# A change to a kernel

A Trainium2 kernel in raw Bass. Each change is traced through the code before it is run; then its result is given, and at the end why.

## The inputs

From the reference program:

~~~python
D_MODEL = 1024
BATCH = 1
SEQ = 256
DEPTH = 2
CHUNK = 64
Q_BLOCK = 128
HEAD_DIM = 64
ATTN_HEADS = D_MODEL // 128
CONV_GROUPS = D_MODEL // 256
HGRN_HEADS = D_MODEL // 256
CONV_WIDTH = 3
ATTN_W = ATTN_HEADS * HEAD_DIM
CONV_C = CONV_GROUPS * HEAD_DIM
HGRN_W = HGRN_HEADS * HEAD_DIM
D_MIX = ATTN_W + CONV_C + HGRN_W
IN_SIZES = (ATTN_W, ATTN_W, ATTN_W, ATTN_HEADS,
            CONV_C, CONV_C, CONV_C,
            HGRN_W, HGRN_W, HGRN_W, HGRN_W)
D_IN = sum(IN_SIZES)
IN_SPLITS = [int(v) for v in np.cumsum(IN_SIZES)[:-1]]
D_FF = (7 * D_MODEL) // 2
N_EXPERTS = 8
TOP_K = 2
N_DENSE = (DEPTH + 1) // 2
N_MOE = DEPTH // 2
EPS = 1e-6
FORGET_BIAS_MEAN = 3.0
MASK_VALUE = -1e30
MASK_LOG_DECAY = -1e4
TINY = 1e-30
GRID_W = 64
A_HEADS = 8
A_KV_HEADS = 2
A_GROUP = A_HEADS // A_KV_HEADS
A_HEAD_DIM = 64
AXIAL_THETA = 10000.0
B_HEADS = 8
B_QK_DIM = 32
B_V_DIM = 2 * B_QK_DIM
B_ROT_DIM = B_QK_DIM // 4
ROPE_THETA = 500000.0
C_HEADS = 8
C_Q_RANK = 384
def setup_inputs(seed=0):
    out = dict(first_inputs(seed))
    for name, value in second_inputs(seed + 1).items():
        if name != "x":
            out[name + "_2"] = value
    return out
def setup_inputs(seed=0):
    import zlib
    import numpy as np
    out = dict(_drawn_inputs(seed))
    spreads = {}
    factors = {'hgrn_lb_logits': 6.948,
     'moe_router_b': 4.407,
     'ln1_g_2': 6.103,
     'a_q_norm_2': 8.0,
     'a_k_norm_2': 8.0,
     'b_lambda_2': 5.302,
     'b_subln_2': 8.0,
     'c_q_norm_2': 8.0,
     'c_kv_norm_2': 8.0,
     'ln2_g_2': 3.248,
     'final_g_2': 2.739}
    for name, (base, spread) in spreads.items():
        noise = np.random.default_rng([zlib.crc32(name.encode()), seed]).standard_normal(out[name].shape)
        drawn = base * np.exp(spread * noise) if base else spread * noise
        out[name] = __import__('jax').numpy.asarray(drawn.astype(out[name].dtype))
    for name, factor in factors.items():
        out[name] = (out[name] * factor).astype(out[name].dtype)
    return out
~~~

## The kernel

This version passes the check below. Parts that the changes do not touch are left out, as marked.

~~~python
import itertools
from contextlib import ExitStack
import numpy as np
import concourse.bass as bass
from concourse import mybir
F32 = mybir.dt.float32
F32R = mybir.dt.float32r
ACT = mybir.ActivationFunctionType
ALU = mybir.AluOpType
AX = mybir.AxisListType.X
P = 128
S = 256
NT = S // P
D = 1024
DK = D // P
DEPTH = 2
HD = 64
NH = 8
LOW = 64
ND = LOW + NH
# ... lines 21 to 30 left out
LEVELS = 8
PB = 4
SUMS = 6
D_FF = 3584
G1 = D_FF // UC
NE = 8
# ... lines 37 to 39 left out
QW = NOPE + ROT
MIX1 = 17
MIX2 = 37
U_FIRST = 2 * MIX1 + 3 * G1
ROUNDS = S // P
GF = 512
GE = D_FF // GF
TG = P + 2 * NE
# ... lines 48 to 50 left out
U_MOE = PER_G * NG
U_SECOND = U_FIRST + U_MOE
U_ALL = U_SECOND + 2 * (MIX2 + 2 * G2)
MOE_ORDER = [0, 1, 2, 3]
# ... lines 55 to 60 left out
V2 = dict(ln1=(0, 8), ln2=(8, 16), aq=(16, 17), ak=(17, 18), bsub=(18, 19), cq=(19, 22),
          ckv=(22, 24), lam=(24, 152), lam_init=(152, 153))
# ... lines 63 to 69 stand in the diff
    def next(self, k=1):
        self.n += k
        return self.n
# ... lines 73 to 75 left out
    def next(self, sem, k=1):
        return self.of.setdefault(sem.name, Count()).next(k)
# ... lines 78 to 80 left out
    def __init__(self, pair, value, place, dst, keys=S, decay=None, less=None):
        self.pair, self.value, self.place, self.dst = pair, value, place, dst
# ... lines 83 to 88 left out
    def __init__(self, dst, tokens=False, scale=1.0, func=ACT.Copy, then=None, layer=None, wide=None, half_tanh=None):
        self.dst, self.tokens, self.scale, self.func = dst, tokens, scale, func
        self.then, self.layer, self.wide, self.half_tanh = then, layer, wide, half_tanh
def build(nc, io):
    ctx = ExitStack()
    with ctx:
        def sem(name):
            return ctx.enter_context(nc.semaphore(name))
        v1_loaded, small_loaded, tables_loaded, stored = (
            sem(n) for n in ("v1_loaded", "small_loaded", "tables_loaded", "out_stored"))
# ... lines 99 to 101 left out
        selectors_cast, consts_set, act_chain, dve_chain = sem("selectors_cast"), sem("consts_set"), sem("act_chain"), sem("dve_chain")
# ... lines 103 to 109 left out
        flogit_done, flogit_taken, softplus_done, lsf_ready, dcum_done, decay_taken, decay_rest = (
# ... lines 111 to 119 stand in the diff
        conv_ready, z_sigmoid, f_clipped, f_logged, decays_ready = (
# ... lines 121 to 157 left out
        top = (nc.sbuf_base + 63) // 64 * 64
        def at(name, shape, offset, dtype=F32):
            return nc.alloc_sbuf_tensor_at(name, shape, dtype, offset=offset)
# ... lines 161 to 168 left out
            def put(self, name, shape, dtype=F32):
                t = at(name, shape, self.top, dtype)
                self.top += rows(shape)
                return t
        base = Region(top)
# ... lines 174 to 184 left out
        hT = base.put("hT", [P, DK, S])
        at_hhi = base.top
        hhi = base.put("hhi", [P, DK, S], F32R)
        at_hlo = base.top
# ... lines 189 to 204 stand in the diff
        rcol = base.put("rcol", [P, 2 * NT])
        arena = base.top
        c1 = Region(arena)
        v1 = c1.put("v1", [P, DEPTH, V1N])
        PS = ctx.enter_context(nc.psum_tensor("PS", [P, 8, 512], F32))
        def banks(b, n):
            return PS[:, b:b + n, :].rearrange("p b c -> p (b c)")
        def pair(t, i):
            return t[:, 2 * i:2 * i + 2, :].rearrange("p t s -> p (t s)")
# ... lines 214 to 217 left out
        tri = c1.put("tri", [P, NT, S])
        future = c1.put("future", [P, 2, P], F32R)
        ident_r = c1.put("ident_r", [P, P], F32R)
        bsum = c1.put("bsum", [P, NT, LEVELS * P])
        lmask = c1.put("lmask", [P, LEVELS, P])
        onehot = c1.put("onehot", [ND, NH, P], F32R)
        lbw = c1.put("lbw", [P, DEPTH, S])
        lb = c1.put("lb", [P, S])
        om = c1.put("om", [P, S])
        yT = c1.put("yT", [P, DK, S])
# ... lines 228 to 245 left out
        ra = Region(rd.top)
# ... lines 247 to 253 stand in the diff
        assert r.top <= ra.top, (r.top, ra.top)
# ... lines 255 to 292 left out
        xg = at("xg", [P, DK, S], at_hlo)
        slots = small[:, 384:400]
# ... lines 295 to 302 stand in the diff
        sg = c2.put("sg", [P, 24, S])
        uhi.append(r.put("uhi2", [P, DK, S], F32R))
# ... lines 305 to 311 stand in the diff
        r = Region(soft)
# ... lines 313 to 317 left out
        cc = r.put("cc", [P, 6, S])
        vc = r.put("vc", [P, NT, 512])
        at_qk = r.top
        qa = r.put("qa", [P, 6, S])
# ... lines 322 to 350 left out
        def vec1(l, name):
            a, b = V1[name]
            return v1[:, l, a:b]
        def vec2(l, name):
            a, b = V2[name]
            return v2[:, l, a:b]
# ... lines 357 to 364 left out
        def fox_heads(l):
            jobs = []
            for t in range(NT):
                for c in range(2):
                    def head(i, c=c):
                        return 4 * c + SLOT[i]
                    def operands(i, t=t, head=head):
                        h = head(i)
                        lo = HD * (h % 2)
                        return (qkT[lo:lo + HD, h // 2, t * P:(t + 1) * P],
                                qkT[lo:lo + HD, 4 + h // 2, 0:(t + 1) * P])
                    jobs.append(Heads(
                        operands, keys=(t + 1) * P,
                        decay=lambda i, t=t, head=head: (onehot[:, head(i), :], nd[:, 0:(t + 1) * P]),
                        value=lambda i, b, head=head: vtok[:, b, head(i) * HD:(head(i) + 1) * HD],
                        place=lambda i: (HD * (SLOT[i] % 2), SLOT[i] // 2),
                        dst=yT[:, 2 * c:2 * c + 2, t * P:(t + 1) * P]))
            return jobs
# ... lines 383 to 423 left out
        def sync_program(sp):
            def load(s):
                if s >= RAW:
                    sp.wait_ge(lo_ready, s - RAW + 1)
                if U_FIRST <= s < U_SECOND:
                    src = io["wm"][MOE_ORDER[s - U_FIRST]]
                else:
                    src = io["ws"][s if s < U_FIRST else s - U_MOE]
                sp.dma_start(raw[s % RAW][:], src).then_inc(raw_landed[s % RAW], 16)
            load(0)
            sp.dma_start(v1[:], io["v1"]).then_inc(v1_loaded, 16)
            for j in range(DK // 2):
                sp.dma_start(xT[:, 2 * j:2 * j + 2, :], io["xT"][:, 2 * j:2 * j + 2, :]).then_inc(x_loaded[j], 16)
# ... lines 437 to 444 stand in the diff
                load(s)
# ... lines 446 to 456 left out
            for name in TABLES2:
                sp.dma_start(tables[name][:], io[name]).then_inc(tables_loaded, 16)
            for s in range(U_SECOND + RAW, U_ALL):
                load(s)
            for j in range(DK // 2):
                sp.wait_ge(h_scaled, 4 * 4 + j + 1)
                sp.dma_start(io["out"][:, 2 * j:2 * j + 2, :], hT[:, 2 * j:2 * j + 2, :]).then_inc(stored, 16)
            sp.wait_ge(stored, 16 * (DK // 2))
        def scalar_program(act):
# ... lines 466 to 468 left out
            def after(sem, k=1):
                act.wait_ge(sem, C.next(sem, k))
            def step(ins):
                ins.then_inc(act_chain, 1)
                act.wait_ge(act_chain, C.next(act_chain))
# ... lines 474 to 515 left out
            def out_of(bank, dst, scale=1.0, func=ACT.Copy, wide=None):
                act.wait_ge(unit_used, take())
                src = PS[:, bank, :] if wide is None else PS[:, bank, :].rearrange("p (t c) -> p t c", t=wide)
                act.activation(dst, src, func, scale=scale).then_inc(drained, 1)
                C.next(drained)
            def fill(n=1, bank=7):
                for _ in range(min(n, len(fillers))):
                    f = fillers.pop(0)
                    out_of(bank, f.dst, f.scale, f.func, f.wide)
            def split_ahead():
                return (fillers.pop(0), take()) if fillers else None
            def take_out(filled):
                if filled:
                    f, used = filled
                    act.wait_ge(unit_used, used)
                    src = PS[:, 7, :] if f.wide is None else PS[:, 7, :].rearrange("p (t c) -> p t c", t=f.wide)
                    if f.half_tanh is not None:
                        act.activation(f.half_tanh, src, ACT.Tanh, scale=0.5)
                    act.activation(f.dst, src, f.func, scale=f.scale).then_inc(drained, 1)
# ... lines 535 to 553 stand in the diff
                turns = list(itertools.accumulate(j.value is not None for j in jobs))
                k = 0
                for n in range(len(jobs) + 2):
                    filled = split_ahead() if n % fill_every == 0 else None
                    if n < len(halves) and halves[n][2] == 0:
                        take()
                    if early and n == len(jobs):
                        early()
                    if n < len(jobs):
                        j, pb, b, w = jobs[n], pbs[n % PB], 2 * (n % 2), jobs[n].keys
                        sp = PS[:, b:b + 2, :].rearrange("p b (h k) -> p b h k", h=2)
                        m, z = stat[:, n % PB, 0:4], stat[:, n % PB, 4:8]
                        if n >= PB:
                            act.wait_ge(turned, turned_before + 2 * turns[n - PB + (jobs[n - PB].value is None)])
                        after(max_ready)
                        for i in range(4):
                            ins = act.activation(pb[:, i, 0:w], sp[:, i // 2, i % 2, 0:w], ACT.Exp, bias=m[:, i:i + 1],
                                                 accum_out=z[:, i:i + 1])
                        ins.then_inc(exped, 1)
                    if n >= 2 and jobs[n - 2].value:
                        after(mixed)
                        act.activation(jobs[n - 2].dst, PS[:, 6, 0:2 * P].rearrange("p (t q) -> p t q", t=2),
                                       ACT.Copy).then_inc(mixed_out, 1)
                        C.next(mixed_out)
                    if 1 <= n <= len(jobs) and jobs[n - 1].value:
                        kb = jobs[n - 1].keys // P
                        tp = banks(4, 2).rearrange("p (h b q) -> p h b q", h=4, b=NT)
                        for two in (slice(0, 2), slice(2, 4)):
                            after(turned)
                            if k >= 2:
                                act.wait_ge(mixed, mixed_before + k - 1)
                            act.activation(pts[k % 2][:, two, 0:kb, :], tp[:, two, 0:kb, :],
                                           ACT.Copy).then_inc(pt_ready, 1)
                        k += 1
                    if ahead:
                        ahead(n)
                    take_out(filled)
                    if behind:
                        behind(n)
            def first_mixer(l):
# ... lines 594 to 609 left out
                act.activation(lf[:], lf[:], ACT.Ln).then_inc(f_logged, 1)
                act.activation(lf2[:], lf2[:], ACT.Ln).then_inc(f_logged, 1)
# ... lines 612 to 620 left out
                act.activation(a, e, ACT.Ln, bias=1.0).then_inc(softplus_done, 1)
# ... lines 622 to 624 left out
                act.activation(nd[0:NH, :], PS[0:NH, 4, 0:S], ACT.Copy, scale=-1.0).then_inc(decay_taken, 1)
                out_of(6, pair(qkT, 3))
                act.wait_ge(drained, C.now(drained))
# ... lines 628 to 636 stand in the diff
                act.activation(aX.rearrange("p (b s) -> p b s", b=2), PS[:, 0:2, 0:2 * P], ACT.Copy).then_inc(cross_taken, 1)
                out_of(7, flat(cc1))
                after(hgrn_done)
                act.activation(pair(yT, 3), PS[:, 5, :], ACT.Copy).then_inc(hgrn_taken, 1)
                fillers.extend(waiting_projections1(l))
                def split_y(j):
                    act.activation(yhi[:, 2 * j:2 * j + 2, :], yT[:, 2 * j:2 * j + 2, :], ACT.Copy).then_inc(y_hi, 1)
                def ahead(n):
                    if n == 0:
                        after(hgrn_taken)
# ... lines 647 to 656 stand in the diff
                        after(hn_applied)
                        after(y_gated)
                        split_y(3)
                attention(fox_heads(l), pb1, pt1, ahead=ahead, behind=behind)
# ... lines 661 to 667 stand in the diff
# ... lines 668 to 679 left out
            def out_to_router():
                gain = norm_gain(3)
# ... lines 682 to 789 left out
            def second_mixer(l):
# ... lines 791 to 797 left out
# ... lines 798 to 804 stand in the diff
                fill()
                fill()
                C.next(rope_done)
                attention(axial_heads(), pb2, pt2)
                fill(1, 4)
                fill()
# ... lines 811 to 823 stand in the diff
# ... lines 824 to 827 left out
                act.activation(hhi[:, 0:4, :], y2[:, 4:8, :], ACT.Copy).then_inc(y_hi, 1)
                for i in range(2):
                    act.wait_ge(unit_used, take())
                    act.activation(qc[0:NOPE, 4 * i:4 * i + 4, :],
                                   banks(2 * i, 2).rearrange("p (h s) -> p h s", s=S)[0:NOPE, :, :], ACT.Copy,
                                   scale=QW ** -0.5).then_inc(drained, 1)
# ... lines 834 to 903 left out
        def vector_program(dve):
# ... lines 905 to 907 left out
            def after(sem, k=1):
                dve.wait_ge(sem, C.next(sem, k))
            def step(ins):
                ins.then_inc(dve_chain, 1)
                dve.wait_ge(dve_chain, C.next(dve_chain))
# ... lines 913 to 945 left out
            def normed(i, split):
                gain = norm_gain(i)
                for j in range(DK // 2 + 1):
# ... lines 949 to 953 left out
                    if j and split:
                        ts = slice(2 * j - 2, 2 * j)
                        after(h_hi)
                        dve.tensor_tensor(hlo[:, ts, :], hT[:, ts, :], hhi[:, ts, :].bitcast(F32),
                                          ALU.subtract).then_inc(h_ready, 1)
# ... lines 959 to 963 left out
            def fill(n=1):
# ... lines 965 to 995 stand in the diff
                wide = lambda x: x[0:n, :].unsqueeze(1).to_broadcast([n, nt, S])
# ... lines 997 to 1002 left out
                dve.tensor_tensor(buf, out[0:n, 0:nt, :], wide(sin), ALU.mult).then_inc(rope_taken, 1)
# ... lines 1004 to 1008 left out
                dve.scalar_tensor_tensor(out=tmp, in0=turned_src, scalar=scale, in1=wide(tables["sinC"][QW:P, :]),
                                         op0=ALU.mult, op1=ALU.mult)
                dve.scalar_tensor_tensor(out=dst, in0=src, scalar=scale, in1=wide(tables["cosC"][NOPE:QW, :]),
                                         op0=ALU.mult, op1=ALU.mult).then_inc(rope_taken, 1)
# ... lines 1013 to 1016 left out
            def gate(n, jj, i, bank):
                dst = pair(mg, 2 * jj + i)
# ... lines 1019 to 1084 left out
            def levels(t, vs):
                for v in vs:
                    b = v % 2 * 2
                    after(level_done)
                    mask = lmask[:, v, :].unsqueeze(1).unsqueeze(1).to_broadcast([P, 2, 2, P])
                    dst = aT[:, t, :] if v == 0 else am
                    dve.tensor_tensor(dst.rearrange("p (b g s) -> p b g s", b=2, g=2),
                                      PS[:, b:b + 2, 0:2 * P].rearrange("p b (g s) -> p b g s", g=2), mask,
                                      ALU.mult).then_inc(level_masked, 1)
                    after(level_masked)
                    if v:
                        dve.tensor_tensor(aT[:, t, :], aT[:, t, :], am[:], ALU.add).then_inc(level_added, 1)
                        after(level_added)
# ... lines 1098 to 1105 left out
            def first_mixer(l):
# ... lines 1107 to 1109 left out
                used = take()
# ... lines 1111 to 1118 stand in the diff
                    dve.tensor_copy(onehot[:], onehot_in[:]).then_inc(selectors_cast, 1)
                    after(selectors_cast)
                    dve.tensor_tensor(lb[:], lbw[:, 1, :], lbw[:, 0, :], ALU.subtract).then_inc(lb_shifted, 1)
# ... lines 1122 to 1147 left out
                dve.scalar_tensor_tensor(out=lsf[:], in0=z, scalar=0.0, in1=a, op0=ALU.min,
                                         op1=ALU.subtract).then_inc(lsf_ready, 1)
# ... lines 1150 to 1153 left out
                dve.scalar_tensor_tensor(out=nd[LOW:ND, :], in0=PS[0:NH, 4, 0:S], scalar=-1.0,
                                         in1=nd[0:NH, :].bitcast(F32),
                                         op0=ALU.mult, op1=ALU.subtract).then_inc(decay_rest, 1)
# ... lines 1157 to 1159 left out
                dve.wait_ge(decayed_ready, C.now(decayed_ready))
# ... lines 1161 to 1173 stand in the diff
                short_conv(l)
                fillers.extend(waiting_projections1(l))
                g = vec1(l, "mix_gain")
                def split_y(j):
                    ts = slice(2 * j, 2 * j + 2)
# ... lines 1179 to 1204 stand in the diff
                    out_to_x(1)
# ... lines 1206 to 1457 left out
            def split_y(lo, y, hi):
                after(y_hi)
                dve.tensor_tensor(lo, y, hi.bitcast(F32), ALU.subtract).then_inc(y_split, 1)
            def second_mixer(l):
# ... lines 1462 to 1466 left out
                scaled(4, pair(qa, 0)).then_inc(rows_taken, 1)
                dve.wait_ge(unit_used, used_next)
                scaled(5, pair(qa, 1)).then_inc(rows_taken, 1)
# ... lines 1470 to 1474 left out
                dve.tensor_reduce(nlam[:, 0:2], pr, AX, ALU.add).then_inc(lam_dotted, 1)
                after(lam_exped)
# ... lines 1477 to 1486 stand in the diff
                attention(diff_heads(), pb2, fill_every=2, fill_at=1)
# ... lines 1488 to 1498 stand in the diff
                fill(len(fillers))
# ... lines 1500 to 1580 left out
        def tensor_program(pe):
# ... lines 1582 to 1586 left out
            def after(sem, k=1):
                pe.wait_ge(sem, C.next(sem, k))
            def empty(b, n, sem):
                emptied[b:b + n] = [(sem, C.next(sem))] * n
            def claim(b, n=1):
                for sem, value in dict.fromkeys(x for x in emptied[b:b + n] if x):
                    pe.wait_ge(sem, value)
                emptied[b:b + n] = [None] * n
            def mm(out, a, b, start, stop):
                return pe.matmul(out, a, b, start=start, stop=stop, skip_group_check=True)
# ... lines 1597 to 1643 left out
            def fill(n=1, bank=7):
                for _ in range(min(n, len(fillers))):
                    project((unit_tok if fillers.pop(0).tokens else unit_T), bank)
# ... lines 1647 to 1668 left out
            def first_units(unit1, bank1, freed1, unit2, bank2, freed2, l, columns):
# ... lines 1670 to 1676 left out
                    unit2(bank2, uhi[l], ulo[l], between=lambda f, k: (f, k) == (0, DK - 1) and norm_sums())
# ... lines 1678 to 1707 stand in the diff
                    ins = mm(out[0:n, t, :], tables["rot" + which][0:n, 0:n], buf[:, t, :], True, True)
# ... lines 1709 to 1826 left out
            def levels(t, vs):
                for v in vs:
                    if v == 0:
                        after(decayed_ready)
                    b = v % 2 * 2
                    claim(b, 2)
                    for h in range(4):
                        lo, g = HD * (h % 2), h // 2
                        own = v == LEVELS - 1
                        k_in = rk[lo:lo + HD, g, t * P:(t + 1) * P] if own else ke[lo:lo + HD, g, v, :]
                        q_in = rq[lo:lo + HD, g, t * P:(t + 1) * P] if own else qe[lo:lo + HD, g, v, :]
                        ins = mm(PS[:, b + h % 2, g * P:(g + 1) * P], k_in, q_in, True, True)
                    ins.then_inc(level_done, 1)
                    empty(b, 2, level_masked)
# ... lines 1841 to 1863 left out
            def first_mixer(l):
                first_units(unit_tok, 6, z_sigmoid, unit_T, 7, rows_taken, 0, True)
# ... lines 1866 to 1872 stand in the diff
# ... lines 1873 to 1878 left out
# ... lines 1879 to 1892 stand in the diff
# ... lines 1893 to 1895 left out
                pe.wait_ge(hn_applied, C.now(hn_applied))
                pe.wait_ge(decay_rest, C.now(decay_rest))
# ... lines 1898 to 1907 stand in the diff
                        keep_warm(1, 8)
                    if n == 5:
# ... lines 1910 to 1919 stand in the diff
            def out_part(wh, wl, k0, c, fs, ks, hi, lo, first):
# ... lines 1921 to 2136 left out
            def over_round(r):
                routed(r)
                with pe.Fori(0, NE) as e:
                    pe.wait_ge(over_tokens, e * 3 + ((r - 1) * NE * 3 + 3))
                    for g in range(GE):
                        n = (r - 1) * NG + g
                        for i in range(PER_G):
# ... lines 2144 to 2148 left out
                            for k in range(4):
                                if i < 4:
                                    kk, cs = 4 * (i % 2) + k, slice(k * GF, (k + 1) * GF)
                                    out, x_hi, x_lo = PS[:, 2 + i // 2, :], xshi[:, kk, :], xslo[:, kk, :]
                                    first, last = kk == 0, kk == DK - 1
                                else:
# ... lines 2155 to 2157 left out
                                    first, last = g == 0 and ff == 0, g == GE - 1 and ff == 3
# ... lines 2159 to 2165 left out
            def second_mixer(l):
                if l == 0:
                    claim(0)
                    keep_warm(0, 12)
# ... lines 2170 to 2176 stand in the diff
                    ins = pe.transpose(PS[:, 3, t * P:(t + 1) * P], qa[:, 5, t * P:(t + 1) * P], ident[:])
# ... lines 2178 to 2180 left out
                claim(0, 3)
# ... lines 2182 to 2188 stand in the diff
                attention(axial_heads(), pb2, pt2)
# ... lines 2190 to 2192 left out
                pe.wait_ge(drained, qkb_done)
# ... lines 2194 to 2202 stand in the diff
# ... lines 2203 to 2277 left out
def constants():
# ... lines 2279 to 2284 left out
    bsum = np.zeros((P, NT, LEVELS, P), f)
    lmask = np.zeros((P, LEVELS, P), f)
# ... lines 2287 to 2313 left out
    for which, (n, sp) in spans.items():
# ... lines 2315 to 2325 stand in the diff
    c["onehot"] = onehot
# ... lines 2327 to 2337 stand in the diff
def k_units(w, cols=UC):
# ... lines 2339 to 2396 left out
    v2 = []
# ... lines 2398 to 2415 left out
    io = {k: nc.dram_tensor(f"in_{k}", a.shape, F32, kind="ExternalInput").ap() for k, a in arrays.items()}
# ... lines 2417 to 2421 left out
~~~

## The check

Each version is built for the chip and then run in the instruction-level simulator with its race detector on. The run must end, and the outputs must be finite and agree with the reference within bounds. A version can fail by a data race, a semaphore race, a deadlock, NaN or inf, wrong values, a read of memory that it has not written, or a refusal by the build. The simulator fills memory that was never written with NaN and refuses most reads of bytes that still belong to an earlier tile. The race detector takes semaphore waits and drains, with what follows from them, as order. Queue order serves between TensorE's matmuls and transposes, except in the row-tile case below; on another engine it does not order a compute instruction's write after an earlier compute instruction's read, whatever the distance. It also counts as data races, when nothing orders them, two engines on one PSUM bank and 32-partition quadrant, reads included; two matmuls from different row tiles of one tiling mode into one bank and quadrant; and two Pool instructions in which different Q7 cores both read or both write the same 16 partitions, the cores being counted from each operand's start partition. A wait on an engine's compute instruction covers its earlier compute instructions. Most reads of SBUF or PSUM bytes last written under another tensor's name are refused, padding included.

## Change 1, to the kernel above

~~~diff
--- before.py
+++ after.py
@@ -63,7 +63,7 @@
 V2N = 153
 LAMBDA_INIT = [0.8 - 0.6 * float(np.exp(-0.3 * l)) for l in range(DEPTH)]
 TABLES1 = ("tri", "future", "bsum", "lmask", "onehot", "lbw")
-TABLES2 = ("cosA", "sinA", "rotA", "cosB", "sinB", "rotB", "cosC", "sinC", "selC", "selCT")
+TABLES2 = ("cosA", "sinA", "rotA", "cosB", "sinB", "rotB", "cosC", "sinC")
 class Count:
     def __init__(self):
         self.n = 0
@@ -111,9 +111,8 @@
             sem(n) for n in ("flogit_done", "flogit_taken", "softplus_done", "lsf_ready", "dcum_done",
                              "decay_taken", "decay_rest"))
         lb_shifted, lb_ready, rq_gated = sem("lb_shifted"), sem("lb_ready"), sem("rq_gated")
-        hn_squared, hn_summed, hn_rooted, hn_inverse, hn_spread, hn_applied = (
-            sem(n) for n in ("hn_squared", "hn_summed", "hn_rooted", "hn_inverse", "hn_spread",
-                             "hn_applied"))
+        hn_squared, hn_summed, hn_logged, hn_inverse, hn_applied = (
+            sem(n) for n in ("hn_squared", "hn_summed", "hn_logged", "hn_inverse", "hn_applied"))
         scored, max_ready, exped, probs_ready, turned, pt_ready, mixed, mixed_out = (
             sem(n) for n in ("scored", "max_ready", "exped", "probs_ready", "turned", "pt_ready",
                              "mixed", "mixed_out"))
@@ -189,16 +188,13 @@
         hlo = base.put("hlo", [P, DK, S], F32R)
         v2 = base.put("v2", [P, DEPTH, V2N])
         vx = base.put("vx", [P, 8 + 64 + 8 + 64])
-        selT = base.put("selT", [16, DK, P], F32R)
+        halves = base.put("halves", [P, P])
         ident = base.put("ident", [P, P])
         ones = base.put("ones", [P, P])
         epsc = base.put("epsc", [P, 1])
         rs = base.put("rs", [16, S])
-        rs_hi = at("rs_hi", [16, S], base.top, F32R)
-        rs_lo = at("rs_lo", [16, S], base.top + 4 * S, F32R)
         small = base.put("small", [P, 512])
         qs1 = base.put("qs1", [P, 1])
-        selw = base.put("selw", [P, DK, 16])
         stat = base.put("stat", [P, PB, 8])
         overflow = base.put("overflow", [1, 1], mybir.dt.int32)
         rstd = base.put("rstd", [P, S])
@@ -247,7 +243,6 @@
         pb1 = [ra.put(f"pb1{i}", [P, 4, S]) for i in range(PB)]
         pt1 = [ra.put(f"pt1{i}", [P, 4, NT, P]) for i in range(2)]
         r = Region(ra.top - rows([P, P]))
-        selT_in = r.put("selT_in", [16, DK, P])
         onehot_in = r.put("onehot_in", [ND, NH, P])
         future_in = r.put("future_in", [P, P])
         qkT = ra.put("qkT", [P, 8, S])
@@ -295,8 +290,7 @@
         gates = small[:, 32:48]
         gsl = small[:, 400:408]
         c2 = Region(arena)
-        tables = {n: c2.put(n, io[n].shape) for n in TABLES2[:-1]}
-        selCT = c2.put("selCT", io["selCT"].shape, F32R)
+        tables = {n: c2.put(n, io[n].shape) for n in TABLES2}
         nlam = c2.put("nlam", [P, 4])
         y2 = c2.put("y2", [P, 12, S])
         r = Region(c2.top)
@@ -305,7 +299,6 @@
         ulo.append(r.put("ulo2", [P, DK, S], F32R))
         assert r.top <= c2.top
         soft = c2.top
-        tables["selCT"] = at("selCT_in", io["selCT"].shape, soft)
         rp = Region(soft)
         pb2 = [rp.put(f"pb2{i}", [P, 4, S]) for i in range(PB)]
         pt2 = [rp.put(f"pt2{i}", [P, 4, NT, P]) for i in range(2)]
@@ -437,8 +430,8 @@
             load(1)
             load(2)
             load(3)
-            for name, t in (("selT", selT_in), ("onehot", onehot_in), ("lbw", lbw), ("ident", ident), ("bsum", bsum),
-                            ("lmask", lmask), ("selw", selw), ("tri", tri), ("future", future_in), ("v2", v2), ("vx", vx),
+            for name, t in (("onehot", onehot_in), ("lbw", lbw), ("ident", ident), ("bsum", bsum),
+                            ("lmask", lmask), ("halves", halves), ("tri", tri), ("future", future_in), ("v2", v2), ("vx", vx),
                             ("iota", iota)):
                 sp.dma_start(t[:], io[name]).then_inc(small_loaded, 16)
             for s in range(4, U_SECOND + RAW):
@@ -535,19 +528,20 @@
                     C.next(drained)
             def head_square(src, sq):
                 act.activation(sq, src, ACT.Square).then_inc(hn_squared, 1)
-            def head_root(bank, rows_, scale):
-                after(hn_summed)
-                act.activation(rs[0:rows_, :], PS[0:rows_, bank, 0:S], ACT.Sqrt, bias=epsc[0:rows_, :],
-                               scale=scale).then_inc(hn_rooted, 1)
-            def head_inverse_root(bank, rows_, scale):
-                after(hn_summed)
-                step(act.activation(rs[0:rows_, :], PS[0:rows_, bank, 0:S], ACT.Ln, bias=epsc[0:rows_, :], scale=scale))
-                act.activation(rs_hi[0:rows_, :], rs[0:rows_, :], ACT.Exp, scale=-0.5)
-                act.activation(rs[0:rows_, :], rs[0:rows_, :], ACT.Exp, scale=-0.5).then_inc(hn_rooted, 1)
-            def head_norm(src, nt, rows_, scale, sq):
+            def head_inverse(pairs, scale=1.0 / HD):
+                for bank, root in pairs:
+                    after(hn_summed)
+                    n = root.shape[1]
+                    act.activation(root, PS[:, bank, 0:n], ACT.Ln, bias=epsc[:], scale=scale).then_inc(hn_logged, 1)
+                for _, root in pairs:
+                    after(hn_logged)
+                    act.activation(root, root, ACT.Exp, scale=-0.5).then_inc(hn_inverse, 1)
+            def head_norm(src, pairs, sq, table=True):
                 head_square(src, sq)
                 fill()
-                head_root(SUMS, rows_, scale)
+                if table:
+                    act.preload_act_table_set("natural_log_exp_and_others")
+                head_inverse(pairs)
                 fill()
             def attention(jobs, pbs, pts, fill_every=1, halves=(), early=None, ahead=None, behind=None):
                 turned_before, mixed_before = C.now(turned), C.now(mixed)
@@ -628,9 +622,11 @@
                 head_square(qkT[:], hT[:])
                 out_of(7, vtok[:, :, 0:UC], wide=NT)
                 cum_exp()
-                head_root(5, 16, 1.0 / HD)
+                act.preload_act_table_set("natural_log_exp_and_others")
+                head_inverse([(4, pair(hT, 0)), (5, pair(hT, 1))])
                 C.next(hn_applied, 4)
                 out_of(6, vtok[:, :, UC:2 * UC], wide=NT)
+                head_inverse([(4, pair(hT, 2)), (5, pair(hT, 3))])
                 out_of(7, flat(cx))
                 out_of(6, flat(cb))
                 after(cross_done)
@@ -647,10 +643,12 @@
                         after(conv_ready)
                         head_square(yT[:, 4:8, :], hT[:, 4:8, :])
                     if n == 2:
-                        head_inverse_root(7, 16, 1.0 / HD)
+                        head_inverse([(7, pair(hT, 2))])
                 def behind(n):
                     if n == 1:
                         act.preload_act_table_set("natural_log_exp_and_others")
+                    if n == 3:
+                        head_inverse([(0, pair(hT, 3))])
                     if n == 4:
                         after(hn_applied)
                         split_y(2)
@@ -661,7 +659,7 @@
                 act.wait_ge(mixed_out, C.now(mixed_out))
                 head_square(yT[:, 0:4, :], hT[:, 0:4, :])
                 take()
-                head_inverse_root(SUMS, 16, 1.0 / HD)
+                head_inverse([(4, pair(hT, 0)), (5, pair(hT, 1))])
                 take()
                 for j in range(2):
                     after(hn_applied)
@@ -798,7 +796,7 @@
                 act.activation(nlam[:, 0:2], nlam[:, 0:2], ACT.Exp).then_inc(lam_exped, 1)
                 act.wait_ge(drained, C.now(drained))
                 after(rows_taken, 2)
-                head_norm(qa[:, 0:5, :], 5, 16, 1.0 / HD, hT[:, 0:5, :])
+                head_norm(qa[:, 0:5, :], [(4, pair(hT, 0)), (5, pair(hT, 1)), (SUMS, hT[:, 4, :])], hT[:, 0:5, :])
                 C.next(hn_applied, 3)
                 after(va_turned)
                 act.activation(va[:].rearrange("p t c -> p (t c)"), PS[:, 3, 0:S], ACT.Copy).then_inc(va_ready, 1)
@@ -811,13 +809,21 @@
                 C.next(rope_done)
                 attention(diff_heads(), pb2, pt2, fill_every=2)
                 act.wait_ge(mixed_out, C.now(mixed_out))
-                head_norm(y2[:, 4:8, :], 4, 16, 1.0 / HD, hT[:, 0:4, :])
+                head_norm(y2[:, 4:8, :], [(4, pair(hT, 0)), (5, pair(hT, 1))], hT[:, 0:4, :], False)
                 C.next(hn_applied, 2)
                 act.activation(yahi[:], y2[:, 0:4, :], ACT.Copy).then_inc(y_hi, 1)
                 fill(max(0, len(fillers) - 12))
                 act.wait_ge(drained, C.now(drained))
                 act.wait_ge(hn_applied, C.now(hn_applied))
-                head_norm(cc[:, 0:5, :], 5, 16, 1.0, hT[:, 0:5, :])
+                head_square(cc[:, 0:5, :], hT[:, 0:5, :])
+                fill()
+                act.preload_act_table_set("natural_log_exp_and_others")
+                after(hn_summed)
+                act.activation(hT[:, 0, :], PS[:, 4, 0:S], ACT.Ln, bias=epsc[:], scale=1.0 / 384)
+                act.activation(hT[:, 1, :], PS[:, 4, S:2 * S], ACT.Ln, bias=epsc[:], scale=1.0 / 256).then_inc(hn_logged, 1)
+                after(hn_logged)
+                act.activation(pair(hT, 0), pair(hT, 0), ACT.Exp, scale=-0.5).then_inc(hn_inverse, 1)
+                fill()
                 after(hn_applied, 3)
                 act.activation(chi[:], cc[:, 0:5, :], ACT.Copy).then_inc(latent_hi, 1)
                 fill(len(fillers))
@@ -965,31 +971,18 @@
                 for _ in range(min(n, len(fillers))):
                     fillers.pop(0)
                     drain()
-            def head_inverse(rows_):
-                after(hn_rooted)
-                step(dve.reciprocal(rs[0:rows_, :], rs[0:rows_, :]))
-                step(dve.tensor_copy(rs_hi[0:rows_, :], rs[0:rows_, :]))
-                dve.tensor_tensor(rs_lo[0:rows_, :], rs[0:rows_, :], rs_hi[0:rows_, :].bitcast(F32),
-                                  ALU.subtract).then_inc(hn_inverse, 1)
-            def head_rest(rows_):
-                after(hn_rooted)
-                dve.tensor_tensor(rs_lo[0:rows_, :], rs[0:rows_, :], rs_hi[0:rows_, :].bitcast(F32),
-                                  ALU.subtract).then_inc(hn_inverse, 1)
-            def head_apply(dst, nt, gain, banks4, first=0):
+            def head_apply(dst, nt, gain, first=0, roots=hT):
                 for t0 in range(first, nt, 2):
-                    b = banks4[(t0 // 2) % len(banks4)]
-                    after(hn_spread)
+                    after(hn_inverse)
                     for t in range(t0, min(t0 + 2, nt)):
-                        ins = dve.scalar_tensor_tensor(
-                            out=dst[:, t, :], in0=dst[:, t, :], scalar=gain(t),
-                            in1=PS[:, b, (t - t0) * S:(t - t0 + 1) * S], op0=ALU.mult, op1=ALU.mult)
+                        ins = dve.scalar_tensor_tensor(out=dst[:, t, :], in0=dst[:, t, :], scalar=gain(t),
+                                                       in1=roots[:, t, :], op0=ALU.mult, op1=ALU.mult)
                     ins.then_inc(hn_applied, 1)
                     C.next(hn_applied)
-            def head_norm(dst, nt, rows_, gain, banks4):
+            def head_norm(dst, nt, gain):
                 fill()
-                head_inverse(rows_)
                 fill()
-                head_apply(dst, nt, gain, banks4)
+                head_apply(dst, nt, gain)
             def rope(buf, nt, n, which, tmp, ready):
                 cos, sin = tables["cos" + which], tables["sin" + which]
                 out = banks(0, (nt + 1) // 2).rearrange("p (t s) -> p t s", s=S)
@@ -1111,8 +1104,7 @@
                 dve.wait_ge(unit_used, used)
                 scaled(7, flat(rq)).then_inc(rows_taken, 1)
                 if l == 0:
-                    after(small_loaded, 16 * 12)
-                    dve.tensor_copy(selT[:], selT_in[:])
+                    after(small_loaded, 16 * 11)
                     dve.tensor_copy(future[:], future_in[:].unsqueeze(1).to_broadcast([P, 2, P]))
                     dve.tensor_copy(ident_r[:], ident[:])
                     dve.memset(nd[:].bitcast(F32), 0.0)
@@ -1161,13 +1153,12 @@
                 step(dve.tensor_copy(kx[:], ke[:, :, LEVELS - 1, :]))
                 drain()
                 decayed(1)
-                head_inverse(16)
                 levels(1, (0, 1))
                 drain()
-                head_apply(qkT, 4, lambda t: qs1[:], [4, 5])
+                head_apply(qkT, 4, lambda t: qs1[:])
                 drain()
                 levels(1, (2, 3, 4))
-                head_apply(qkT, 8, lambda t: vec1(l, "kg"), [4, 5], first=4)
+                head_apply(qkT, 8, lambda t: vec1(l, "kg"), first=4)
                 drain()
                 levels(1, (5, 6, 7))
                 drain()
@@ -1179,26 +1170,22 @@
                     after(y_hi)
                     dve.tensor_tensor(ylo[:, ts, :], yT[:, ts, :], yhi[:, ts, :].bitcast(F32),
                                       ALU.subtract).then_inc(y_split, 1)
-                def amid(n):
-                    if n == 3:
-                        head_rest(16)
                 def behind(n):
                     if n == 1:
                         dve.wait_ge(drained, C.now(drained))
                         dve.scalar_tensor_tensor(out=flat(rgs), in0=flat(rq), scalar=1.0, in1=flat(rgs), op0=ALU.add,
                                                  op1=ALU.mult).then_inc(gate_made, 1)
                     if n == 3:
-                        head_apply(yT[:, 4:8, :], 4, lambda t: g[:, 4 + t:5 + t], [7, 0])
+                        head_apply(yT[:, 4:8, :], 4, lambda t: g[:, 4 + t:5 + t], roots=hT[:, 4:8, :])
                         dve.wait_ge(hn_applied, C.now(hn_applied))
                         after(gate_made)
                         dve.scalar_tensor_tensor(out=pair(yT, 3), in0=pair(yT, 3), scalar=0.5, in1=flat(rgs),
                                                  op0=ALU.mult, op1=ALU.mult).then_inc(y_gated, 1)
                         split_y(2)
                         split_y(3)
-                attention(fox_heads(l), pb1, amid=amid, behind=behind)
+                attention(fox_heads(l), pb1, behind=behind)
                 take()
-                head_rest(16)
-                head_apply(yT[:, 0:4, :], 4, lambda t: g[:, t:t + 1], [4, 5])
+                head_apply(yT[:, 0:4, :], 4, lambda t: g[:, t:t + 1])
                 split_y(0)
                 split_y(1)
                 if l == 0:
@@ -1477,10 +1464,9 @@
                 step(dve.tensor_tensor(nlam[:, 2:3], nlam[:, 1:2], nlam[:, 0:1], ALU.subtract))
                 step(dve.tensor_tensor(nlam[:, 2:3], nlam[:, 2:3], vec2(l, "lam_init"), ALU.subtract))
                 step(dve.tensor_scalar(nlam[:, 3:4], vec2(l, "aq"), HD ** -0.5, None, ALU.mult))
-                head_norm(qa, 5, 16, lambda t: nlam[:, 3:4] if t < 4 else vec2(l, "ak"), [4, 5, SUMS])
+                head_norm(qa, 5, lambda t: nlam[:, 3:4] if t < 4 else vec2(l, "ak"))
                 if l == 0:
                     after(tables_loaded, 16 * len(TABLES2))
-                    dve.tensor_copy(selCT[:], tables["selCT"][:]).then_inc(selectors_cast, 1)
                 rope(qa[:, 0:5, :], 5, P, "A", hT[:, 0:5, :], hn_applied)
                 attention(axial_heads(), pb2)
                 rope(qkb[:], 8, P, "B", hT[:], drained)
@@ -1488,11 +1474,19 @@
                 g = nlam[:, 3:4]
                 step(dve.tensor_scalar(g, vec2(l, "lam_init"), -1.0, 1.0, ALU.mult, ALU.add))
                 step(dve.tensor_tensor(g, g, vec2(l, "bsub"), ALU.mult))
-                head_norm(y2[:, 4:8, :], 4, 16, lambda t: g, [4, 5])
+                head_norm(y2[:, 4:8, :], 4, lambda t: g)
                 split_y(yalo[:], y2[:, 0:4, :], yahi[:])
                 fill(max(0, len(fillers) - 12))
                 gains = lambda t: vec2(l, "cq")[:, t:t + 1] if t < 3 else vec2(l, "ckv")[:, t - 3:t - 2]
-                head_norm(cc, 5, 16, gains, [4, 5, 3])
+                fill()
+                fill()
+                after(hn_inverse)
+                for t in range(5):
+                    ins = dve.scalar_tensor_tensor(out=cc[:, t, :], in0=cc[:, t, :], scalar=gains(t), in1=hT[:, t // 3, :],
+                                                   op0=ALU.mult, op1=ALU.mult)
+                    if t % 2 or t == 4:
+                        ins.then_inc(hn_applied, 1)
+                        C.next(hn_applied)
                 after(latent_hi)
                 dve.tensor_tensor(clo[:], cc[:, 0:5, :], chi[:].bitcast(F32), ALU.subtract).then_inc(latent_ready, 1)
                 rope_c(cc[NOPE:QW, 5:6, :], cc[NOPE:QW, 5:6, :], cc[QW:P, 5:6, :], y2[NOPE:QW, 8:9, :], 1.0)
@@ -1678,30 +1672,20 @@
                 empty(bank2, 1, freed2)
                 C.next(h_scaled, 4)
                 split_in_pairs(h_ready)
-            def head_sums(nt, sel_of, rows_, sq, bank):
-                claim(bank)
-                after(hn_squared)
-                for t in range(nt):
-                    ins = mm(PS[0:rows_, bank, 0:S], sel_of(t), sq[:, t, :], t == 0, t == nt - 1)
-                ins.then_inc(hn_summed, 1)
-                empty(bank, 1, hn_rooted)
-            def head_spread(nt, selT_of, rows_, banks4, first=0):
+            def head_sums(sq, nt, banks_, first=0):
                 if first == 0:
-                    after(hn_inverse)
-                for t0 in range(first, nt, 2):
-                    b = banks4[(t0 // 2) % len(banks4)]
+                    after(hn_squared)
+                for t0, b in zip(range(first, nt, 2), banks_):
                     claim(b)
                     for t in range(t0, min(t0 + 2, nt)):
-                        out = PS[:, b, (t - t0) * S:(t - t0 + 1) * S]
-                        mm(out, selT_of(t), rs_hi[0:rows_, :], True, False)
-                        ins = mm(out, selT_of(t), rs_lo[0:rows_, :], False, True)
-                    ins.then_inc(hn_spread, 1)
-                    empty(b, 1, hn_applied)
-            def head_norm(nt, sel_of, selT_of, rows_, sq, banks4):
+                        ins = mm(PS[:, b, (t - t0) * S:(t - t0 + 1) * S], halves[:], sq[:, t, :], True, True)
+                    ins.then_inc(hn_summed, 1)
+                    empty(b, 1, hn_logged)
+                    C.next(hn_applied)
+            def head_norm(sq, nt, banks_):
                 fill()
-                head_sums(nt, sel_of, rows_, sq, SUMS)
+                head_sums(sq, nt, banks_)
                 fill()
-                head_spread(nt, selT_of, rows_, banks4)
             def rope(buf, nt, n, which):
                 out = banks(0, (nt + 1) // 2).rearrange("p (t s) -> p t s", s=S)
                 for t in range(nt):
@@ -1866,7 +1850,7 @@
                 project(unit_tok, 6, True)
                 project(unit_T, 5)
                 if l == 0:
-                    after(small_loaded, 16 * 12)
+                    after(small_loaded, 16 * 11)
                     after(selectors_cast)
                 keys_turned()
                 decay_sums(0)
@@ -1879,14 +1863,12 @@
                 levels(0, (6, 7))
                 project(unit_tok, 7)
                 decay_sums(1)
-                head_sums(8, lambda t: selw[:, t, :], 16, hT, 5)
+                head_sums(hT, 4, [4, 5])
                 project(unit_tok, 6)
                 levels(1, (0, 1))
-                head_spread(4, lambda t: selT[:, t, :], 16, [4, 5])
+                head_sums(hT, 8, [4, 5], first=4)
                 project(unit_T, 7)
-                levels(1, (2, 3))
-                head_spread(8, lambda t: selT[:, t, :], 16, [4, 5], first=4)
-                levels(1, (4,))
+                levels(1, (2, 3, 4))
                 project(unit_T, 6)
                 levels(1, (5, 6, 7))
                 across()
@@ -1898,10 +1880,10 @@
                 held = []
                 def amid(n):
                     if n == 2:
-                        head_sums(4, lambda t: selw[:, 4 + t, :], 16, hT[:, 4:8, :], 7)
+                        head_sums(hT[:, 4:8, :], 2, [7])
                 def behind(n):
                     if n == 3:
-                        head_spread(4, lambda t: selT[:, 4 + t, :], 16, [7, 0])
+                        head_sums(hT[:, 4:8, :], 4, [0], first=2)
                         for k in (4, 6, 0, 2):
                             coming[k] = (y_split, C.next(y_split))
                         claim(1)
@@ -1910,10 +1892,9 @@
                         held.extend(out_half_begun(4, 0, yhi, ylo))
                 attention(fox_heads(l), pb1, pt1, amid=amid, behind=behind)
                 assert not fillers
-                head_sums(4, lambda t: selw[:, t, :], 16, hT[:, 0:4, :], SUMS)
+                head_sums(hT, 4, [4, 5])
                 out_half_ended(*held, 4, 0, yhi, ylo)
                 begun = out_half_begun(4, 1, yhi, ylo)
-                head_spread(4, lambda t: selT[:, t, :], 16, [4, 5])
                 out_half_ended(*begun, 4, 1, yhi, ylo)
                 out_half(0, 0, yhi, ylo)
                 out_half(0, 1, yhi, ylo)
@@ -2170,7 +2151,7 @@
                 first_units(unit_T, 4, rows_taken, unit_T, 5, rows_taken, 1, False)
                 project(unit_T, SUMS, True)
                 fillers.extend(waiting_projections2())
-                head_norm(5, lambda t: selw[:, t, :], lambda t: selT[:, t, :], 16, hT, [4, 5, SUMS])
+                head_norm(hT, 5, [4, 5, SUMS])
                 qa_done = C.now(hn_applied)
                 claim(3)
                 for t in range(NT):
@@ -2182,7 +2163,6 @@
                 pe.wait_ge(hn_applied, qa_done)
                 if l == 0:
                     after(tables_loaded, 16 * len(TABLES2))
-                    after(selectors_cast)
                 rope(qa[:, 0:5, :], 5, P, "A")
                 after(rope_done)
                 pe.wait_ge(va_ready, C.now(va_ready))
@@ -2194,9 +2174,17 @@
                 rope(qkb[:], 8, P, "B")
                 after(rope_done)
                 attention(diff_heads(), pb2, pt2, fill_every=2)
-                head_norm(4, lambda t: selw[:, t, :], lambda t: selT[:, t, :], 16, hT, [4, 5])
+                head_norm(hT, 4, [4, 5])
                 fill(max(0, len(fillers) - 12))
-                head_norm(5, lambda t: tables["selC"][:, t, :], lambda t: selCT[:, t, :], 16, hT, [4, 5, 3])
+                fill()
+                claim(4)
+                after(hn_squared)
+                for t in range(5):
+                    ins = mm(PS[:, 4, t // 3 * S:(t // 3 + 1) * S], ones[:], hT[:, t, :], t == 0, t in (2, 4))
+                ins.then_inc(hn_summed, 1)
+                empty(4, 1, hn_logged)
+                C.next(hn_applied, 3)
+                fill()
                 fill(len(fillers))
                 coming["y", 0] = (y_split, C.next(y_split))
                 branch_unit(6, yahi, yalo)
@@ -2315,11 +2303,6 @@
         c["cos" + which], c["sin" + which], c["rot" + which] = rotary(n, sp)
     turn = c.pop("rotC").sum(0)[NOPE:QW, None]
     c["sinC"] = np.concatenate([c["sinC"], turn * c["sinC"][NOPE:QW]])
-    sel_c = np.zeros((P, 5, 16), f)
-    sel_c[:, 0:3, 0] = 1 / 384
-    sel_c[:, 3:5, 1] = 1 / 256
-    c["selC"] = sel_c
-    c["selCT"] = np.ascontiguousarray((sel_c != 0).astype(f).transpose(2, 1, 0))
     onehot = np.zeros((ND, NH, P), f)
     for lo in (0, LOW):
         onehot[lo:lo + NH] = np.eye(NH, dtype=f)[:, :, None]
@@ -2327,11 +2310,7 @@
     c["ident"] = np.eye(P, dtype=f)
     c["iota"] = np.broadcast_to(np.arange(1, P + 1, dtype=f), (P, P)).copy()
     half = np.arange(P) // HD
-    selw = np.zeros((P, DK, 16), f)
-    for k in range(DK):
-        selw[np.arange(P), k, 2 * k + half] = 1
-    c["selw"] = selw
-    c["selT"] = np.ascontiguousarray(selw.transpose(2, 1, 0))
+    c["halves"] = (half[:, None] == half[None, :]).astype(f)
     return c
 def by_part(v):
     return np.moveaxis(v.reshape(*v.shape[:-1], -1, P), -1, 0)
~~~

### Trace

1. Inventory of the diff.
- `TABLES2` goes from ten names to eight (`selC`, `selCT` out).
- `hn_rooted` and `hn_spread` go; `hn_logged` comes.
- Base region: `selT`, `selw`, `rs_hi`, `rs_lo` out; `halves` [P,P] in.
- Staging region: `selT_in` out, so `onehot_in` and `future_in` move down 4096 B. `c2`: `selCT` out.
- Sync queue: `selT` and `selw` out of the list, `halves` added.
- ACT: `head_inverse` does Ln from PSUM into `hT`, then Exp in place. Calls change in both mixers, with a hand-written form for `cc`.
- DVE: `head_apply` reads `hT` instead of PSUM; the `small_loaded` count changes; a hand-written `cc` apply is added.
- PE: `head_sums` writes full-width sums with `halves`, banks freed by `hn_logged`; the spreads go.
- Constants: `halves` added.

2. DMA counts. The new list holds onehot, lbw, ident, bsum, lmask, halves, tri, future, v2, vx, iota: 11 names. Both printed waits are `16 * 11`, the full total, so no partial count is used. The tables use `16 * len(TABLES2)` = 128 on both sides. `halves` is read by PE after that `small_loaded` wait. The second `selectors_cast` increment and its PE wait go together; one increment and one wait each remain.

3. Moved staging. Relative to the start of `qkT`, `onehot_in` was [3584,7680) and is now [-512,3584); `future_in` was [7680,8192) and is now [3584,4096). Could an early write of `pair(qkT,0)` hit `onehot_in` before DVE copies it? That range held `selT_in` before. The copies ran selT, future, ident_r, memset, onehot, and only onehot carries `.then_inc(selectors_cast, 1)`. No increment lay between the selT copy and the onehot copy, so any cross-engine order that protected `selT_in` also covers onehot. The top only falls. The base shrinks by 4096 + 512 - 512 = 4096 B, so space is no concern.

4. Operands. `halves[k,m]` is 1 where k and m share a 64-row half. K = M = 128 and N = 256 fp32, so two chunks fill one 2 KiB bank. Every output partition gets its own head's sum. `start=True` on the second chunk clears bits, not data, as the Trainium skill's PSUM page states, and nothing accumulates there. ACT reads [P,512] with a [P,1] bias and a scale of 1/64. DVE now takes SBUF inputs with all partitions starting at 0: legal.

5. First mixer, qk norm. ACT squares `qkT` into all of `hT`, giving `hn_squared` +1. PE `head_sums(hT, 4, [4, 5])` waits for it once and gives `hn_summed` +2. ACT overwrites chunks 0-1 after the first and 2-3 after the second. PE's second call (`first=4`) skips the square wait, but the single square covered chunks 4-7; `claim(4)` and `claim(5)` wait `hn_logged` 1 and 2. ACT's second call takes `hn_summed` 3, 4 and writes chunks 4-7. ACT's own counts: the Ln loop does not advance `hn_logged`, the Exp loop waits 1, 2, then 3, 4. All increments come from ACT in order. DVE waits `hn_inverse` 1..4 in four applies and gives `hn_applied` +4. PE counts 2+2 and ACT `C.next(hn_applied, 4)`: equal.

6. Does adding ACT's second inverse before `out_of(7, flat(cx))` close a cycle? PE order is project 7, sums, project 6, levels 0-1, sums, project 7. ACT drains 7, inverts, drains 6, inverts, drains 7: the same order. PE's levels 0-1 need DVE's `decayed(1)` and masks, which precede DVE's first wait on `hn_inverse`. The bodies of `decay_sums` and `cum_exp` are left out, but `cum_exp()` precedes the inverse on ACT and `decayed(1)` precedes the applies. No cycle appears.

7. Fox attention has 4 jobs, n = 0..5. ACT's square of `yT[:, 4:8]` writes `hT` 4-7; did DVE finish its reads of the old roots? It waits `conv_ready`, needed for short_conv's output, and `short_conv` follows the applies on DVE. At n=2, PE sums chunks 4-5 into bank 7 and ACT inverts `pair(hT, 2)`. At n=3, PE sums `sq[:, 2:4]`, that is `hT` 6-7, into bank 0, and ACT inverts `pair(hT, 3)`. The chunk sets are disjoint. `roots=hT[:, 4:8, :]` matches.

8. The new block is ACT at n=3. PE's `behind(3)` needs bank 0, whose last scores were n=2, already exponentiated. For transposes and mixing PE needs `pt_ready` and `mixed_out`, which ACT issues before `behind(3)`; `take_out` also precedes it. No score job n=4 exists. DVE's n=3 apply waits on both inverses, and previously waited on PE's work at that same point. No cycle.

9. Tail of fox. `head_sums(hT, 4, [4, 5])` now runs while the half from n=5 is held. Could that half live in 4 or 5? Its body is left out, but the passing code spread into 4 and 5 while `begun` was open, and c=0 still receives k0=0 later; this fits outputs in other banks. `claim` records guard the attention's use. DVE's root reads are followed by `hn_applied`, ACT's `split_y`, then DVE's wait on `y_hi`, so later writes to `hT` are ordered.

10. Second mixer, qa. Three sums go to banks 4, 5, 6; roots are pair 0, pair 1 and `hT[:, 4, :]` with n=256. PE, ACT and DVE all count `hn_applied` 3. Rope then writes `hT[:, 0:5, :]` on DVE, a write after its own reads. It is passed `hn_applied` as `ready`, whose wait must precede use of `qa` by its role; the body is partly left out.

11. y2 norm. Two banks, pairs 0 and 1, `hn_applied` +2. ACT waits `hn_applied, C.now(...)` before squaring `cc` into `hT`: this orders DVE's reads before the overwrite.

12. cc norm. t=0 starts bank 4 and clears the whole bank. t=1,2 add to columns 0:256. t=3 has start False on clear bits, so it overwrites 256:512, and t=4 adds. `t // 3` gives 0,0,0,1,1. ACT reads with 1/384 and 1/256, assuming `ones` holds 1.0 (its set line is left out). Only the second Ln increments, but a wait on it covers the first. Exp covers both chunks. DVE increments at t=1,3,4: three, matching `C.next(hn_applied, 3)` and `after(hn_applied, 3)`. PE reads all five squares before `hn_summed`, so the Ln over chunks 0-1 is ordered. The fills pair: PE two, ACT two, DVE two.

13. Tables. Ln and Exp share `natural_log_exp_and_others` in the Trainium skill's ScalarE page. Preloads that come early or are missing cost only time if the builder inserts loads. `halves` as a parameter of ACT's `attention` is local to it.

14. Weighing: no fault stands. The riskiest access is the root written in place over squares in `hT`, closed by `after(hn_summed)` before and `hn_applied` or `conv_ready` afterwards. The residual risk is in left-out lines that might use `hT`, `ones` or a removed name. The forecast is a pass.

Verdict before the run: it passes the check (chance of passing: 84 in 100).

### Result

The version passed the check. It also gave the right result on a Trainium2 chip.

## Why change 1 passed

A near version failed with a data race:

~~~text
RaceCondition: Single-core race (core 0)
READ(qa_175) without proper synchronization with prior op WRITE(qa_175) which is DVE instruction #1010, but this READ is only synchronized with DVE instructions through #1008.
Prior Instruction I-7184 : DVE TensorScalarPtr wait:S[hn_inverse]>=17 out=[dt.float32@qa_175_set:[[1536, 128], [1, 256]]] in=[dt.float32@qa_175_set:[[1536, 128], [1, 256]], dt.float32@nlam_158_set+3:[[4, 128], [1, 1]], dt.float32@hT_66_set:[[2048, 128], [1, 256]]] op0=AluOpType.mult reverse0=False op1=AluOpType.mult reverse1=False apply_transpose=False is_tensor_scalar_addr=False is_scalar_tensor_tensor=True is_tensor_tensor_scan=False negate_second_output=False 
[cut]
~~~

From that version to this one:

~~~diff
--- before.py
+++ after.py
@@ -1682,4 +1682,5 @@
                     ins.then_inc(hn_summed, 1)
                     empty(b, 1, hn_logged)
+                    C.next(hn_applied)
             def head_norm(sq, nt, banks_):
                 fill()
@@ -2183,4 +2184,5 @@
                 ins.then_inc(hn_summed, 1)
                 empty(4, 1, hn_logged)
+                C.next(hn_applied, 3)
                 fill()
                 fill(len(fillers))
~~~

The weak spot is PE's private count of `hn_applied`. The removed spread blocks ended in `empty(b, 1, hn_applied)`, which calls `C.next` and so advanced that count. The new `head_sums` frees its banks with `empty(b, 1, hn_logged)`, so the count needs its own line, `C.next(hn_applied)` for each pair.

PE later takes `qa_done = C.now(hn_applied)` and waits `pe.wait_ge(hn_applied, qa_done)` before `rope(qa[:, 0:5, :], 5, P, "A")`. By the printed lines, each first mixer adds 2+2+1+1+2 = 8. The write in the message waits `hn_inverse` >= 17, so 16 inverses went before; with the three groups of `qa` (two pairs and a single chunk), `qa_done` is 19, DVE's own total.

Without that line the printed `head_sums` never raises PE's count, so `qa_done` is stale and the wait orders nothing new. The message shows this: DVE #1010, a gain multiply into `qa` with roots from `hT`, while the read is synchronised only through #1008. The reader is cut off; likely it is PE's rope matmul on `buf[:, t, :]`. The rule, that a cross-engine read needs a wait covering the write, comes from the check and the message.

The trace in hindsight. Steps 5 and 10 decide it: the first gives PE's 2+2, the second says "PE, ACT and DVE all count `hn_applied` 3". Recounted, these hold, and the near version's race shows what that count guards. Step 10 stopped short of the consumer, though: it spoke of rope's `ready` argument and did not follow `qa_done` into `pe.wait_ge(hn_applied, qa_done)`; the closing step named `hT` reuse as the riskiest access instead. Step 9 (the held half's banks), step 12 (`ones` holding 1.0) and part of step 6 (`decay_sums`, `cum_exp`) rested on left-out lines; the pass settles them for this program.

To carry over. When a change removes a block that also advanced an engine's private semaphore count, find each later `C.now` on that semaphore and recount it against the producer's increments, through to the read it guards.
